# A change to a kernel

A Trainium2 kernel in Tile. Each change is traced through the code before it is run; then its result is given, and at the end why.

## The inputs

From the reference program:

~~~python
D_MODEL = 1024
BATCH = 1
SEQ = 256
DEPTH = 1
PLE_DIM = 256
EPS = 1e-6
SSD_HEADS = 16
SSD_HEAD_DIM = 64
SSD_INNER = SSD_HEADS * SSD_HEAD_DIM
SSD_GROUPS = 2
SSD_STATE = 64
SSD_CONV = 4
SSD_CHUNK = 128
SSD_CONV_CH = SSD_INNER + 2 * SSD_GROUPS * SSD_STATE
ATT_HEADS = 16
ATT_HEAD_DIM = 64
ATT_INNER = ATT_HEADS * ATT_HEAD_DIM
MOBA_BLOCK = 256
MOBA_TOPK = 3
MOBA_QCHUNK = 16
ROPE_THETA = 10000.0
IN_SPLITS = (SSD_INNER, SSD_CONV_CH, SSD_HEADS, ATT_INNER, ATT_INNER, ATT_INNER, D_MODEL, D_MODEL)
IN_WIDTH = 7440
N_GROUPS = 4
EXPERTS_PER_GROUP = 8
TOPK_IN_GROUP = 2
D_EXPERT = 256
kernel_name = "hybrid_ssd_moba_hiermoe_block"
~~~

The reference program's inputs, by name, type and shape:

~~~text
x: float32 [1, 256, 1024]
p: float32 [1, 1, 256, 256]
positions: int32 [1, 256]
attn_norm_w: float32 [1, 1024]
w_in: float32 [1, 1024, 7440]
conv_w: float32 [1, 4, 1280]
conv_b: float32 [1, 1280]
dt_bias: float32 [1, 16]
a_log: float32 [1, 16]
d_skip: float32 [1, 16]
ssd_norm_w: float32 [1, 1024]
w_ssd_out: float32 [1, 1024, 1024]
w_attn_out: float32 [1, 1024, 1024]
w_out: float32 [1, 1024, 1024]
moe_norm_w: float32 [1, 1024]
w_router_group: float32 [1, 1024, 4]
b_router_group: float32 [1, 4]
w_router_expert: float32 [1, 1024, 32]
b_router_expert: float32 [1, 32]
w_exp_gate: float32 [1, 4, 8, 1024, 256]
w_exp_up: float32 [1, 4, 8, 1024, 256]
w_exp_down: float32 [1, 4, 8, 256, 1024]
ple_norm_w: float32 [1, 1024]
w_ple: float32 [1, 256, 1024]
w_ple_gate: float32 [1, 1024, 1024]
final_norm_w: float32 [1024]
~~~

## The kernel

This version passes the check below. Parts that the changes do not touch are left out, as marked.

~~~python
from collections import deque
import numpy as np
import concourse.bass as bass
import concourse.tile as tile
from concourse import mybir
from concourse.bass import ds
F32 = mybir.dt.float32
F32R = mybir.dt.float32r
BF16 = mybir.dt.bfloat16
I32 = mybir.dt.int32
U32 = mybir.dt.uint32
AF = mybir.ActivationFunctionType
OP = mybir.AluOpType
AX = mybir.AxisListType
ET = mybir.EngineType
PSUM = bass.MemoryType.PSUM
DRAM = bass.MemoryType.DRAM
P = 128
D = 1024
S = 256
NT = S // P
NK = D // P
NE = 32
CAP = 32
PREFETCH = {171: 5, 100: 2, 170: 1, 130: 3, 108: 1, 155: 5}
SPLIT_AHEAD = 2
SPLIT_UNTIL = 56
LOAD_AHEAD = 4
LOAD_UNTIL = 26
NPRE = 22
FIRST = 1
SCORES_FIRST = 200
NT1 = ((6, 0), (7, 0))
OUT_ACT = 384
GU_ORDER = {(7, 1): ((0, 1, 2), (3,))}
EARLY_SPLITS = 5
SPLIT_FIRST = 260
PLE_AT = 72
EMBED_AT = 6
MAXOV = 16
EPS = 1e-6
NPAGE = 24
NQUART = 4
BIG = -1.0e30
MAGIC = 12582912.0
IN_CHUNKS = (
# ... lines 47 to 52 left out
def columns(widths):
    at, o = {}, 0
    for n, w in widths:
        at[n] = (o, w)
        o += w
    return at, o
CST, CSTW = columns((("slot1", 32), ("io32", 32), ("gid", 32), ("io16", 16), ("eid", 1), ("r32", 8)))
PAR, PARW = columns((("mnw", 8), ("pnw", 8), ("br", 36), ("even", 8)))
EARLY, EARLYW = columns((("triu", 128), ("zero", 128), ("cmask", 128), ("ones", 128), ("invf", 32),
                         ("cw", 40), ("cb", 10), ("snw", 8), ("dskip", 8), ("alog", 16), ("dtb", 16)))
CSAW = EARLY["cw"][0]
def two_over_pi_parts():
# ... lines 65 to 69 left out
    for _ in range(6):
# ... lines 71 to 74 left out
        e -= 11
    return parts
def split_row_blocks(w, cols):
    out = []
    for c0, cw in cols:
        for h in range(2):
            out.append(w[h * 512:(h + 1) * 512, c0:c0 + cw].reshape(4, P, cw).transpose(1, 0, 2).reshape(-1))
    return np.concatenate(out)
def rows_apart(w):
    e, r, c = w.shape
    return np.ascontiguousarray(w.reshape(e, r // P, P, c).transpose(0, 2, 1, 3)).reshape(e, r, c)
def feature_cols(v):
    return v.reshape(-1, P).T
def lay_out(a):
    half = [(0, 512), (512, 512)]
    c = np.zeros((P, CSTW), np.float32)
    ca = np.zeros((P, CSAW), np.float32)
    i = np.arange(P)
    def put(n, v):
        m, d = (CST, c) if n in CST else (EARLY, ca)
        d[:, m[n][0]:m[n][0] + m[n][1]] = v
    put("triu", i[:, None] <= i[None, :])
    put("ones", 1.0)
    put("cmask", np.where(i[None, :] <= i[:, None], 0.0, BIG))
    put("invf", 10000.0 ** (-np.arange(32) / 32))
    put("slot1", np.arange(1, 33))
    put("io32", np.arange(32))
    put("gid", np.arange(32) // 8)
    put("io16", np.arange(16))
    put("eid", i[:, None])
    put("r32", CAP * np.arange(1, 9))
    f = lambda n: np.asarray(a[n])[0]
    every = lambda v: np.broadcast_to(v, (P, len(v)))
    par = np.concatenate([
        feature_cols(f("moe_norm_w")),
        feature_cols(f("ple_norm_w")),
        every(np.concatenate([f("b_router_group"), f("b_router_expert")])),
        np.zeros((P, 8), np.float32),
    ], axis=1)
    par1 = np.concatenate([
        np.concatenate([feature_cols(f("conv_w")[t]) for t in range(4)], axis=1),
        feature_cols(f("conv_b")),
        feature_cols(f("ssd_norm_w")),
        feature_cols(np.repeat(f("d_skip"), 64)),
        every(f("a_log")),
        every(f("dt_bias")),
    ], axis=1)
    wr = np.concatenate([f("w_router_group"), f("w_router_expert")], axis=1)
    return {
        "ident": np.eye(P, dtype=np.float32),
        "cst": c,
        "rank_c": np.concatenate([i[:, None] < i[None, :], np.ones((P, P))], axis=1).astype(mybir.dt.np(BF16)),
        "csa": ca,
        "par": np.ascontiguousarray(par),
        "par1": np.ascontiguousarray(par1),
        "x": np.asarray(a["x"])[0],
        "p": np.asarray(a["p"])[0, 0],
        "pos": np.ascontiguousarray(np.asarray(a["positions"])[0].reshape(NT, P).T),
        "anw": f("attn_norm_w")[None],
        "fnw": np.asarray(a["final_norm_w"])[None],
        "wr": np.ascontiguousarray(wr.reshape(NK, P, 36).transpose(1, 0, 2)),
        "w_in": split_row_blocks(f("w_in"), [(c0, cw) for _, c0, cw in IN_CHUNKS]),
        "w_so": split_row_blocks(f("w_ssd_out"), half),
        "w_ao": split_row_blocks(f("w_attn_out"), half),
        "w_o": split_row_blocks(f("w_out"), half),
        "w_pg": split_row_blocks(f("w_ple_gate"), half),
        "w_ple": f("w_ple"),
        "w_g": rows_apart(f("w_exp_gate").reshape(NE, D, 256)),
        "w_u": rows_apart(f("w_exp_up").reshape(NE, D, 256)),
        "w_d": rows_apart(f("w_exp_down").reshape(NE, 256, D)),
    }
def build(tc, nc, A, out):
    from contextlib import ExitStack
    with ExitStack() as ctx:
        ctx.enter_context(tc.manual_schedule(engines={ET.SP}))
        emit(ctx, tc, nc, A, out)
def emit(ctx, tc, nc, A, out):
    V, SC, PE, G, SP = nc.vector, nc.scalar, nc.tensor, nc.gpsimd, nc.sync
    kp = ctx.enter_context(tc.tile_pool(name="keep", bufs=1))
    sm = ctx.enter_context(tc.tile_pool(name="small", bufs=2))
    pgp = ctx.enter_context(tc.tile_pool(name="pages", bufs=NPAGE))
    qp = ctx.enter_context(tc.tile_pool(name="quarter", bufs=NQUART))
    psp = ctx.enter_context(tc.tile_pool(name="psum", bufs=1, space=PSUM))
    drp = ctx.enter_context(tc.tile_pool(name="dram", bufs=1, space=DRAM))
    def pg(shape, name, dt=F32):
        return pgp.tile([P] + shape, dt, tag="pg", name=name)
    def qt(shape, name, dt=F32):
        return qp.tile([P] + shape, dt, tag="qt", name=name)
    def acc(name, n=2):
        return [psp.tile([P, 512], F32, tag="acc", name=f"{name}_{i}", bufs=4) for i in range(n)]
    def ps1(shape, name, parts=P, dt=F32):
        return psp.tile([parts] + shape, dt, tag="s", name=name, bufs=2)
    def ps2(shape, name, parts=P, dt=F32):
        return psp.tile([parts] + shape, dt, tag="pt", name=name, bufs=1)
    def ps3(shape, name, parts=P):
        return psp.tile([parts] + shape, F32, tag="o", name=name, bufs=1)
    mm = lambda o, l, r, start, stop: PE.matmul(o, l, r, start=start, stop=stop, skip_group_check=True)
    def mmh(o, l, r, start, stop):
        with tc.high_priority(offset=FIRST):
            mm(o, l, r, start, stop)
    def late(f):
        return lambda *a, **k: tc.keep_in_program_order(f(*a, **k))
    cst = kp.tile([P, CSTW], F32, name="cst")
    par = kp.tile([P, PARW], F32, name="par")
    C = lambda n: cst[:, CST[n][0]:CST[n][0] + CST[n][1]]
    R = lambda n: par[:, PAR[n][0]:PAR[n][0] + PAR[n][1]]
    x_sb = pg([NT, D], "x_sb")
    early = pg([2048], "early")
    E_ = lambda n: early[:, EARLY[n][0]:EARLY[n][0] + EARLY[n][1]]
    eo = [EARLYW]
    def et(shape, parts=P):
        n = int(np.prod(shape))
        a = early[0:parts, eo[0]:eo[0] + n]
        eo[0] += n
        assert eo[0] <= 2048
        if len(shape) == 1:
            return a
        names = "abcd"[:len(shape)]
        return a.rearrange(f"p ({' '.join(names)}) -> p {' '.join(names)}", **dict(zip(names, shape)))
    xn = pg([NT, D], "xn")
    spread = lambda n: bass.AP(tensor=A[n].tensor, offset=A[n].offset, ap=[[0, P], [1, D]])
    ident = kp.tile([P, P], F32, name="ident")
# ... lines 197 to 215 left out
    def w_load(b):
        n, h, src, off, cw = blocks[b]
        t = pg([4, cw], f"wr{b}")
        raws[b] = t
        tf = t.rearrange("p k c -> p (k c)")
        for o, n in ((0, 2 * cw), (2 * cw, 2 * cw)) if b == 0 else ((0, 4 * cw),):
            SP.dma_start(tf[:, o:o + n], bass.AP(tensor=A[src].tensor, offset=A[src].offset + off + o,
                                                 ap=[[4 * cw, P], [1, n]]))
            if b == 0 and o == 0:
                SP.dma_start(x_sb[:, 1, :], A["x"][P:2 * P, :])
    def split(hi, lo, raw, pieces, scales=None):
        n = raw.shape[1]
        if scales is not None:
            for i in range(n):
                sc = scales[:, i:i + 1]
                SC.activation(hi[:, i], raw[:, i], AF.Copy, scale=sc)
                V.scalar_tensor_tensor(lo[:, i], raw[:, i], sc, hi[:, i].bitcast(F32), op0=OP.mult, op1=OP.subtract)
            return
        st = n // pieces
        for i in range(pieces):
            split_rows(hi, lo, raw, slice(i * st, (i + 1) * st))
    def split_rows(hi, lo, raw, s):
        SC.copy(hi[:, s], raw[:, s])
        V.tensor_tensor(lo[:, s], raw[:, s], hi[:, s].bitcast(F32), op=OP.subtract)
    def w_split(b):
        cw = blocks[b][4]
        his[b], los[b] = pg([4, cw], f"wh{b}", F32R), pg([4, cw], f"wl{b}", F32R)
        with tc.high_priority(offset=SPLIT_FIRST if b > 2 else 1):
            split(his[b], los[b], raws.pop(b), 2)
    w_load(0)
    w_load(1)
    pos_i = kp.tile([P, NT], I32, name="pos_i")
    SP.dma_start(pos_i, A["pos"])
    rank_c = kp.tile([P, 2 * P], BF16, name="rank_c")
# ... lines 250 to 254 left out
    mhalf = kp.tile([P, 4], F32, name="mhalf")
    G.memset(mhalf, -0.5)
    def rms_inv(ss, n, scale, eps, name, E=V):
        v = sm.tile([P, n], F32, name="v" + name, tag="rv")
        r = sm.tile([P, n], F32, name="r" + name, tag="rr")
        E.tensor_scalar(v, ss, scale, eps, op0=OP.mult, op1=OP.add)
        G.tensor_tensor(r, v, mhalf[:, 0:n], op=OP.pow)
        return r
    hT_hi, hT_lo = pg([NK, S], "hT_hi", F32R), pg([NK, S], "hT_lo", F32R)
    inv1 = {}
    def norm_factor(t):
        if t == 0:
            ss = sm.tile([P, 2], F32, name="ss0")
# ... lines 268 to 270 left out
            tot = sm.tile([P, 1], F32, name="tot0")
            V.tensor_tensor(tot, ss[:, 0:1], ss[:, 1:2], op=OP.add)
        else:
# ... lines 274 to 276 left out
            tot = sm.tile([P, 1], F32, name="tot1")
            SC.activation(pg([D], "sq1"), x_sb[:, t, :], AF.Square, accum_out=tot)
        inv1[t] = rms_inv(tot, 1, 1.0 / D, EPS, f"a{t}")
    def norm_scale(t):
        for j in range(2):
            s = slice(512 * j, 512 * j + 512)
            if t:
                SC.activation(xn[:, t, s], xn[:, t, s], AF.Copy, scale=inv1[t])
            else:
                V.scalar_tensor_tensor(xn[:, t, s], x_sb[:, t, s], inv1[t], anb[:, s], op0=OP.mult, op1=OP.mult)
    def norm_transpose(t, j, between=lambda: None):
        ts_ = slice(t * P, (t + 1) * P)
        pt = ps1([4, P], f"hTp{t}{j}")
        for k4 in range(4):
            k = 4 * j + k4
            PE.transpose(pt[:, k4, :], xn[:, t, k * P:(k + 1) * P], ident)
        between()
        ks = slice(4 * j, 4 * j + 4)
        SC.copy(hT_hi[:, ks, ts_], pt)
        V.tensor_tensor(hT_lo[:, ks, ts_], pt, hT_hi[:, ks, ts_].bitcast(F32), op=OP.subtract)
    start = tc.manual_schedule(engines={ET.PE, ET.Activation, ET.DVE})
    start.__enter__()
    def row_splits(b):
        his[b], los[b] = (pg([4, blocks[b][4]], f"w{i}{b}", F32R) for i in "hl")
        rows = iter(range(4))
        def some_rows():
            i = next(rows)
            split_rows(his[b], los[b], raws[b], slice(i, i + 1))
            if i == 3:
                raws.pop(b)
        return some_rows
# ... lines 308 to 316 left out
    CW = lambda tap, f: cwh[:, tap * 10 + f:tap * 10 + f + 1]
    CB = lambda f: cwh[:, 40 + f:41 + f]
    trig = {}
    def emit_trig():
        W = NT * 32
# ... lines 322 to 327 left out
        posf = sm.tile([P, NT], F32, name="posf", tag="posf")
# ... lines 329 to 336 left out
        V.tensor_scalar(rd, pr, MAGIC, MAGIC, op0=OP.add, op1=OP.subtract)
        V.tensor_tensor(pr, pr, rd, op=OP.subtract)
# ... lines 339 to 341 left out
        V.tensor_scalar(r2, q, MAGIC, MAGIC, op0=OP.add, op1=OP.subtract)
        V.tensor_tensor(q, q, r2, op=OP.subtract)
# ... lines 344 to 346 left out
        for i, dst in enumerate((cs, sn)):
# ... lines 348 to 351 left out
    T = {}
# ... lines 353 to 394 left out
    def ensure(b, ahead=None):
        if ahead is None:
            ahead = SPLIT_AHEAD if b < SPLIT_UNTIL else 1
        while splitted[0] <= min(b + ahead, len(blocks) - 1):
            while loaded[0] <= min(splitted[0] + (LOAD_AHEAD if b < LOAD_UNTIL else 1), len(blocks) - 1):
                w_load(loaded[0])
                loaded[0] += 1
            w_split(splitted[0])
            splitted[0] += 1
    def conv_silu(ps, raw, u, f0, nf, name):
        for i in range(nf // 2):
            SC.copy(raw[:, 2 * i:2 * i + 2], ps[i])
        for f in range(nf):
            SC.activation(u[:, f, :], ps[f // 2][:, f % 2, :], AF.Identity, scale=CW(3, f0 + f), bias=CB(f0 + f))
        for f in range(nf):
            for d in (1, 2, 3):
                V.scalar_tensor_tensor(u[:, f, d:S], raw[:, f, 0:S - d], CW(3 - d, f0 + f), u[:, f, d:S],
                                       op0=OP.mult, op1=OP.add)
        SC.activation(raw, u, AF.Tanh)
        V.scalar_tensor_tensor(u, raw, 1.0, u, op0=OP.add, op1=OP.mult)
    def ev_bc():
        ssd_s = pg([4, 512], "ssd_s")
        T["ssd_s"] = ssd_s
        raw = ssd_s[:, 0].rearrange("p (f s) -> p f s", f=2)
        T["bc"] = ssd_s[:, 1].rearrange("p (f s) -> p f s", f=2)
        conv_silu(T.pop("ps_bc"), raw, T["bc"], 8, 2, "bc")
    def ev_x(c):
        if c == 0:
            T["xraw"] = pg([NK, S], "xraw")
            T["xs"] = pg([NK, S], "xsT")
        s = slice(4 * c, 4 * c + 4)
        conv_silu(T.pop(f"ps_x{c}"), T["xraw"][:, s], T["xs"][:, s], 4 * c, 4, f"x{c}")
        if c == 1:
            T.pop("xraw")
# ... lines 429 to 446 left out
    def ev_z(c):
        ps = T.pop(f"ps_z{c}")
        if c == 0:
            T["gz"] = pg([NK, S], "gz")
        for i in range(2):
            g = T["gz"][:, 4 * c + 2 * i:4 * c + 2 * i + 2]
            SC.activation(g, ps[i], AF.Tanh, scale=0.5)
            V.scalar_tensor_tensor(g, g, 1.0, ps[i], op0=OP.add, op1=OP.mult)
    def ev_g(n, c):
        ps = T.pop(f"ps_{n}{c}")
        if c == 0:
            T["t" + n] = pg([NK, S], "t" + n)
        for i in range(2):
            SC.activation(T["t" + n][:, 4 * c + 2 * i:4 * c + 2 * i + 2], ps[i], AF.Tanh, scale=0.5)
# ... lines 461 to 466 left out
        SC.activation(u, ab, AF.Exp, scale=-1.0)
        V.tensor_scalar(d, u, 2.0, None, op0=OP.add)
        V.reciprocal(d, d)
        V.tensor_tensor(s, u, d, op=OP.mult)
        V.tensor_tensor(z, s, s, op=OP.mult)
# ... lines 472 to 474 left out
        V.scalar_tensor_tensor(q, q, 2.0, s, op0=OP.add, op1=OP.mult)
# ... lines 476 to 482 left out
    def ssd():
# ... lines 484 to 501 left out
        scr = drp.tile([16, NT, P], F32, name="scr")
        SP.dma_start(scr, acT)
        LT = []
# ... lines 505 to 534 left out
        XC = pg([NT, D], "XC")
# ... lines 536 to 557 left out
        for _ in range(4):
# ... lines 559 to 579 left out
    def ssd_norm():
# ... lines 581 to 591 left out
        sc_ = sm.tile([P, 4], F32, name="ssqc", bufs=1)
        V.tensor_copy(sc_.rearrange("p (g t) -> p g t", g=2), pss[:, :, :, 0])
        inv = rms_inv(sc_, 4, 1.0 / 512, 4 * EPS, "ssd")
        for _ in range(3):
# ... lines 596 to 612 left out
        dst = pg([NK, S], f"rT{w}")
# ... lines 614 to 634 left out
    def attention():
# ... lines 636 to 638 left out
        def scores(f):
# ... lines 640 to 649 left out
            m, nm, su = (sm.tile([P, 4], F32, name=f"{n}{f}", tag=n, bufs=3) for n in ("m", "nm", "su"))
# ... lines 651 to 667 left out
        def trans(h):
            pt = ps2([3, P], f"eT{h}")
            for j in range(3):
                PE.transpose(pt[:, j, :], ex[h][:, j * P:(j + 1) * P], ident)
            (SC.copy if h % 2 else V.tensor_copy)(ex[h].rearrange("p (a b) -> p a b", a=3), pt)
        def pv(f):
            o = ps3([S], f"o{f}")
            for j in range(2):
                for hh in (1, 0):
                    h = 2 * f + hh
                    r = (0, S) if j == 0 else (S, 3 * P)
                    i = mm(o[64 * hh:64 * hh + 64, j * P:S], v[:, j, 64 * h:64 * h + 64], ex[h][:, r[0]:r[1]],
                           j == 0, j == 1)
                    if (j, hh) != (0, 1):
                        tc.keep_in_program_order(i)
            del ex[2 * f], ex[2 * f + 1]
            SC.copy(OT_hi[:, f, :], o)
            V.tensor_tensor(OT_lo[:, f, :], o, OT_hi[:, f, :].bitcast(F32), op=OP.subtract)
        for f in range(9):
# ... lines 687 to 697 left out
        T["OT_hi"], T["OT_lo"] = OT_hi, OT_lo
    EW = {}
    PG_ORDER = [(0, 0), (0, 1), (1, 0), (1, 1)]
    pgraw, tail = [], {}
    nload = [0]
    def expert_load(e, w):
        if w == "d":
            t = pg([2, D], f"wd{e}")
            SP.dma_start(t, A["w_d"][e].rearrange("(p c) d -> p c d", c=2))
        else:
            t = pg([NK, 256], f"w{w}{e}")
            SP.dma_start(t, A["w_" + w][e].rearrange("(p k) f -> p k f", k=NK))
        EW[w, e] = t
    def ple_load():
        tail["wple"] = pg([2, D], "wple")
        SP.dma_start(tail["wple"], A["w_ple"].rearrange("(k p) d -> p k d", p=P))
    def rows_load():
        page = pg([D + 2 * NT * 256], "rows")
        tail["pin"] = page[:, 0:NT * 256].rearrange("p (t f) -> p t f", t=NT)
        SP.dma_start(tail["pin"], A["p"].rearrange("(t p) f -> p t f", p=P))
        tail["fnw"] = page[:, NT * 256:NT * 256 + D]
        tail["pT"] = page[:, NT * 256 + D:].rearrange("p (k s) -> p k s", k=2)
        SP.dma_start(tail["fnw"], spread("fnw"))
    def ple_gate_load(kh, c):
        raw = pg([4, 512], f"pgr{kh}{c}")
        SP.dma_start(raw.rearrange("p k c -> p (k c)"),
                     bass.AP(tensor=A["w_pg"].tensor, offset=A["w_pg"].offset + (2 * c + kh) * P * 2048,
                             ap=[[2048, P], [1, 2048]]))
        pgraw.append(raw)
    queue = deque((expert_load, 4 * q + j, w) for q in range(NE // 4) for w in "gud" for j in range(4))
    queue.insert(PLE_AT, (ple_load,))
    queue.insert(PLE_AT, (rows_load,))
    queue.extend((ple_gate_load, kh, c) for kh, c in PG_ORDER)
    def prefetch(n):
        for _ in range(min(n, len(queue))):
            f, *a = queue.popleft()
            f(*a)
            nload[0] += 1
    sides = deque()
    def step(n=1):
        for _ in range(n):
            while sides:
                try:
                    next(sides[0])
                    break
                except StopIteration:
                    sides.popleft()
    step_no = [0]
    PRE = PREFETCH
    def tick():
        step()
        step_no[0] += 1
        prefetch(PRE.get(step_no[0], 0))
    def run(gen):
        for _ in gen:
            tick()
    b = 0
    T["dtv"] = kp.tile([P, NT, 16], F32, name="dtv")
# ... lines 756 to 817 left out
    V.tensor_tensor(wrw[:, :, 0:36], wrw[:, :, 0:36], R("mnw")[:, :, None].to_broadcast([P, NK, 36]), op=OP.mult)
# ... lines 819 to 842 left out
    lg = kp.tile([P, NT, 40], F32, name="lg")
    G.memset(lg[:, :, 4:8], BIG)
    mk = kp.tile([P, NT, NE], BF16, name="mk")
    comb = kp.tile([P, NT, NE], F32, name="comb")
    rk1 = kp.tile([P, NT, NE], F32, name="rk1")
    fac = kp.tile([P, NT, 2], F32, name="fac")
    nov_i = kp.tile([1, 1], I32, name="nov")
    def tn(shape, name, dt=F32, bufs=2):
        return sm.tile([P] + shape, dt, name=name, tag=name.rstrip("01"), bufs=bufs)
    half = lambda c: slice(512 * c, 512 * c + 512)
    ssm = [kp.tile([P, 2 + t], F32, name=f"ssm{t}") for t in range(NT)]
    xmT, plg, invm, top = {}, {}, {}, {}
    def x_mid(t, a, n):
        s = slice(a, a + n)
        V.scalar_tensor_tensor(x_sb[:, t, s], psos[t, a][:, 0:n], 0.5, x_sb[:, t, s],
                               op0=OP.mult, op1=OP.add)
    def x_square(t, a, n, i):
        SC.activation(qt([n], f"sqm{t}{i}"), x_sb[:, t, a:a + n], AF.Square, accum_out=ssm[t][:, i:i + 1])
    def x_trans(t, k0, n):
        pt = ps1([n, P], f"xmT{t}{k0}")
        for i in range(n):
            PE.transpose(pt[:, i, :], x_sb[:, t, (k0 + i) * P:(k0 + i + 1) * P], ident)
        xT = qt([n, P], f"xmTs{t}{k0}")
        SC.copy(xT, pt)
        for i in range(n):
            xmT[t, k0 + i] = xT[:, i]
    def x_logits(t, ks):
        if ks[0] == 0:
            plg[t] = (ps2 if t else ps3)([64], f"plg{t}")
        for k in ks:
            mm(plg[t], xmT.pop((t, k)), wrw[:, k, :], k == 0, k == NK - 1)
    def x_inv(t):
        sst = tn([1], f"sst{t}")
        V.tensor_reduce(sst, ssm[t], axis=AX.X, op=OP.add)
        invm[t] = rms_inv(sst, 1, 1.0 / D, EPS, f"m{t}")
    def x_fac(t):
        V.tensor_scalar(fac[:, t, 0:1], invm[t], 0.5, None, op0=OP.mult)
        V.scalar_tensor_tensor(fac[:, t, 1:2], invm[t], 0.5, invm[t], op0=OP.mult, op1=OP.mult)
# ... lines 881 to 904 left out
    def rank(t):
        prk = (ps2 if t else ps3)([NE], f"prk{t}")
        if t:
            mm(prk, onesb, mk[:, 0, :], True, False)
        mm(prk, trisb, mk[:, t, :], t == 0, True)
        V.scalar_tensor_tensor(rk1[:, t, :], prk, 1.0, mk[:, t, :], op0=OP.add, op1=OP.mult)
    def combine(t):
        g8, e8, oh1, oh2 = top[t]
        ng = tn([1], f"ng{t}")
        V.tensor_scalar(ng, g8[:, 0:1], -1.0, None, op0=OP.mult)
        d2 = tn([1], f"dd{t}")
        V.tensor_tensor(d2, e8[:, 1:2], e8[:, 0:1], op=OP.subtract)
        ge, gs = tn([4], f"ge{t}"), tn([1], f"gs{t}")
        SC.activation(ge, lg[:, t, 0:4], AF.Exp, bias=ng, accum_out=gs)
        SC.activation(d2, d2, AF.Exp)
        yield
        V.tensor_tensor(oh2, mk[:, t, :], oh1, op=OP.subtract)
        yield
        x_fac(t)
        yield
        V.scalar_tensor_tensor(gs, d2, 1.0, gs, op0=OP.add, op1=OP.mult)
        yield
        V.reciprocal(gs, gs)
        V.scalar_tensor_tensor(oh2, oh2, d2, oh1, op0=OP.mult, op1=OP.add)
        yield
        V.tensor_scalar(comb[:, t, :], oh2, gs, None, op0=OP.mult)
    def weave(*gens):
        gens = list(gens)
        while gens:
            for g in list(gens):
                try:
                    next(g)
                except StopIteration:
                    gens.remove(g)
    def count_rounds():
# ... lines 940 to 949 left out
        for _ in range(4):
            yield
        V.tensor_reduce(total, pm, axis=AX.X, op=OP.add)
        yield
        V.tensor_copy(nov_i, total)
        yield
    def select(sel, q, t):
        V.tensor_tensor(sel[:, t], rk1[:, t, 4 * q:4 * q + 4, None].to_broadcast([P, 4, CAP]),
                        C("slot1")[:, None, :].to_broadcast([P, 4, CAP]), op=OP.is_equal)
    def new_sel(q):
        return sm.tile([P, NT, 4, CAP], F32, name=f"sel{q}", tag="sel", bufs=2)
    def flat(sel, t):
        return sel[:, t].rearrange("p e c -> p (e c)")
    def gather_tiles(n, name):
        return [a[:, 0:4 * n].rearrange("p (k n) -> p k n", k=4) for a in acc("gat" + name)]
    def gather_mm(pgts, t, rhs):
        for k in range(NK):
            mm(pgts[k // 4][:, k % 4, :], x_sb[:, t, k * P:(k + 1) * P], rhs, t + k % 4 == 0, t == NT - 1)
    def gather_out(dst, pgts, ks, E):
        k, n = ks[0], len(ks)
        o = pgts[k // 4][:, k % 4:k % 4 + n]
        if E is V:
            V.tensor_tensor(dst[:, k:k + n, :], o, R("mnw")[:, k:k + n, None].to_broadcast(list(o.shape)), op=OP.mult)
        else:
            for i in range(n):
                SC.activation(dst[:, k + i, :], o[:, i], AF.Copy, scale=R("mnw")[:, k + i:k + i + 1])
    hTg = {}
    middle = tc.manual_schedule(engines={ET.PE, ET.Activation, ET.DVE, ET.Pool})
    middle.__enter__()
    ensure(b + 2), ensure(b + 3)
    out_proj(1, 0, 0, 512, range(4))
    x_mid(0, 0, 512)
# ... lines 982 to 990 left out
    out_proj(1, 1, 0, 512, (2, 3))
    his.pop(b + 2), los.pop(b + 2)
    x_logits(0, range(8))
    x_mid(1, 0, 512)
    x_square(1, 0, 512, 0)
    first = choose(0)
    for _ in range(5):
# ... lines 998 to 1005 left out
    out_proj(1, 1, 768, 256, (2, 3))
    his.pop(b + 3), los.pop(b + 3)
    mT = None
    x_mid(1, 768, 256)
# ... lines 1010 to 1014 left out
    x_logits(1, range(3, 8))
    sel = new_sel(0)
    select(sel, 0, 0)
    weave(choose(1))
    pgts = gather_tiles(P, "0")
    gather_mm(pgts, 0, flat(sel, 0))
    rank(1)
    select(sel, 0, 1)
    hT0 = pg([NK, 256], "hTg0")
    gather_mm(pgts, 1, flat(sel, 1))
    weave(combine(0))
    for k in (0, 4):
        gather_out(hT0[:, :, 0:P], pgts, (k, k + 1), V)
        gather_out(hT0[:, :, 0:P], pgts, (k + 2, k + 3), SC)
    hTg[0], hTg["page"] = (hT0[:, :, 0:P], sel), hT0
    weave(combine(1))
    prefetch(NPRE - nload[0])
    middle.__exit__(None, None, None)
    for _ in count_rounds():
        pass
    pgts = psos = wrw = None
    def gather(dst, rhs_of, n, name, E=V):
        pgts = gather_tiles(n, name)
        for t in range(NT):
            gather_mm(pgts, t, rhs_of(t))
        gather_out(dst, pgts, range(4), V)
        gather_out(dst, pgts, range(4, 8), E)
    def gather_quad(q):
        if q % 2 == 0:
            hTg["page"] = pg([NK, 256], f"hTg{q}")
        g, sel = hTg["page"][:, :, P * (q % 2):P * (q % 2) + P], new_sel(q)
        for t in range(NT):
            select(sel, q, t)
        gather(g, lambda t: flat(sel, t), P, str(q), SC)
        hTg[q] = g, sel
    def factors(sel, n, name):
        pf = ps3([2], "pf" + name, parts=n)
        for t in range(NT):
            mm(pf, sel(t), fac[:, t, :], t == 0, t == NT - 1)
        f = sm.tile([P, 2], F32, name="f" + name, tag="f", bufs=2)
        V.tensor_copy(f[0:n], pf)
        return f
    def hidden(pgu, f, n, name, filler=lambda: None):
        hq = qt([512], "hq" + name)
        hd = hq[:, 0:256]
        SC.activation(hd[0:n], pgu[:, 0:256], AF.Tanh, scale=f[0:n, 0:1])
        V.scalar_tensor_tensor(hd[0:n], hd[0:n], 1.0, pgu[:, 0:256], op0=OP.add, op1=OP.mult)
        V.scalar_tensor_tensor(hd[0:n], hd[0:n], f[0:n, 1:2], pgu[:, 256:512], op0=OP.mult, op1=OP.mult)
        filler()
        pt = ps2([2, n], "hdT" + name)
        for c in range(2):
            PE.transpose(pt[:, c, :], hd[0:n, c * P:(c + 1) * P], ident[0:n, 0:n])
        hT = hq[:, 256:512].rearrange("p (c n) -> p c n", c=2)
        SC.copy(hT[:, :, 0:n], pt)
        return hT
    def weights_T(sq, sw, n, name):
        pw = ps2([NT, P], "swT" + name, parts=n)
        for t in range(NT):
            PE.transpose(pw[:, t, :], sq[:, t * n:(t + 1) * n], ident)
        sw = sw.rearrange("p (t n) -> p t n", t=NT)
        SC.copy(sw[0:n], pw)
        return sw
    ys = []
    def scatter(sw, y, n, name):
        before = ys[0] if ys else x_sb
        if not ys:
            ys.append(pg([NT, D], "y_sb"))
        for t in range(NT):
            for c, po in enumerate(acc(f"sca{name}{t}")):
                s = slice(512 * c, 512 * c + 512)
                mm(po, sw[0:n, t, :], y[c][0:n], True, True)
                V.tensor_tensor(ys[0][:, t, s], before[:, t, s], po, op=OP.add)
    def combine_weights(q, sel):
        sq = qt([512], f"selw{q}")
        for t in range(NT):
            V.tensor_tensor(sq[:, t * P:(t + 1) * P].rearrange("p (e c) -> p e c", e=4), sel[:, t],
                            comb[:, t, 4 * q:4 * q + 4, None].to_broadcast([P, 4, CAP]), op=OP.mult)
        sw = weights_T(sq, sq[:, 256:512], P, str(q))
        return sw, factors(lambda t: flat(sel, t), P, str(q))
    def down(q, js, py, hT):
        for c in range(2):
            for n in range(2):
                for j in js:
                    mm(py[n][32 * j:32 * j + 32, :], hT[:, c, 32 * j:32 * j + 32],
                       EW["d", 4 * q + j][:, c, 512 * n:512 * n + 512], c == 0, c == 1)
        for j in js:
            EW.pop(("d", 4 * q + j))
    def quad(q, filler=lambda: None):
        if q:
            gather_quad(q)
        g, sel = hTg.pop(q)
        if q % 2:
            hTg.pop("page")
        es = range(4 * q, 4 * q + 4)
        pgu = ps1([512], f"gu{q}")
        for i, w in enumerate("gu"):
            if (q, i) == (7, 1):
                sw, f = combine_weights(q, sel)
            for js in GU_ORDER.get((q, i), ((0, 1, 2, 3),)):
                for k in range(NK):
                    for j in js:
                        mm(pgu[32 * j:32 * j + 32, 256 * i:256 * i + 256], g[:, k, 32 * j:32 * j + 32],
                           EW[w, 4 * q + j][:, k, :], k == 0, k == NK - 1)
                for j in js:
                    EW.pop((w, 4 * q + j))
                prefetch(len(js) - (q == 0 and i == 1))
        if q < 7:
            sw, f = combine_weights(q, sel)
        hT = hidden(pgu, f, P, str(q), filler)
        if q == 7:
            return sw, hT
        py = acc(f"py{q}")
        down(q, range(4), py, hT)
        prefetch(4)
        y = [qt([512], f"ye{q}{c}") for c in range(2)]
        for c in range(2):
            (V.tensor_copy if c else SC.copy)(y[c], py[c])
        scatter(sw, y, P, str(q))
    def overflow_rounds():
        nov = nc.values_load(nov_i, min_val=0, max_val=MAXOV - 1,
                             skip_runtime_bounds_check_because="512 choices fill at most 15 rounds beyond the first")
        with tc.For_i(0, nov, 1) as it:
            work = qt([512], "owork")
            pc = ps2([1], "ocnt", parts=NE)
            for t in range(NT):
# ... lines 1140 to 1154 left out
            V.tensor_tensor(oh, C("io16")[0:NE, None, :].to_broadcast([NE, 8, MAXOV]),
                            posr[:, :, None].to_broadcast([NE, 8, MAXOV]), op=OP.is_equal)
            V.tensor_tensor(oh, oh, ind[:, :, None].to_broadcast([NE, 8, MAXOV]), op=OP.mult)
            rhs, rhsb = work[0:NE, 16:16 + 2 * MAXOV], work[0:NE, 48:48 + MAXOV].bitcast(BF16)
            V.tensor_reduce(rhs[:, 0:MAXOV], oh.rearrange("p r i -> p i r"), axis=AX.X, op=OP.add)
            V.tensor_scalar(rhs[:, 0:MAXOV], rhs[:, 0:MAXOV], C("eid")[0:NE], None, op0=OP.mult)
            V.tensor_tensor(oh, oh, C("r32")[0:NE, :, None].to_broadcast([NE, 8, MAXOV]), op=OP.mult)
            V.tensor_reduce(rhs[:, MAXOV:2 * MAXOV], oh.rearrange("p r i -> p i r"), axis=AX.X, op=OP.add)
            V.tensor_copy(rhsb, rhs)
# ... lines 1164 to 1168 left out
            V.tensor_copy(lsi, pl[0:1, :])
            e = nc.values_load(lsi[0:1, ds(it, 1)], engines=[ET.SP, ET.DVE], min_val=0, max_val=NE - 1,
                               skip_runtime_bounds_check_because="an index of an expert")
            cur = sm.tile([P, NT, 2], F32, name="ocur", bufs=1)
            off = sm.tile([P, 1], F32, name="ooff", bufs=1)
            V.tensor_copy(off, lst[:, ds(it + MAXOV, 1)])
            V.tensor_copy(cur[:, :, 0:1], rk1[:, :, ds(e, 1)])
            V.tensor_copy(cur[:, :, 1:2], comb[:, :, ds(e, 1)])
            so = work[:, 128:128 + NT * CAP].rearrange("p (t c) -> p t c", t=NT)
            slots = work[:, 96:96 + CAP]
            V.tensor_scalar(slots, C("slot1"), off, None, op0=OP.add)
            for t in range(NT):
                V.tensor_scalar(so[:, t], slots, cur[:, t, 0:1], None, op0=OP.is_equal)
                V.tensor_scalar(work[:, 192 + t * CAP:192 + (t + 1) * CAP], so[:, t], cur[:, t, 1:2], None, op0=OP.mult)
            g = qt([NK, CAP], "ohTg")
            gather(g, lambda t: so[:, t], CAP, "o")
            pgu = ps1([512], "guo", parts=CAP)
            for i, w in enumerate(("w_g", "w_u")):
                for k2 in range(0, NK, 2):
                    ow = qt([2, 256], f"o{w}{k2}")
                    SP.dma_start(ow, A[w][ds(e, 1)].rearrange("a (p k) f -> p (a k) f", k=NK)[:, k2:k2 + 2, :])
                    for k in range(2):
                        mm(pgu[:, 256 * i:256 * i + 256], g[:, k2 + k, :], ow[:, k, :], k2 + k == 0, k2 + k == NK - 1)
            g = ow = None
            sw = weights_T(work[:, 192:192 + NT * CAP], work[:, 256:512], CAP, "o")
            f = factors(lambda t: so[:, t], CAP, "o")
            hT = hidden(pgu, f, CAP, "o")
            for n in range(2):
                s = slice(512 * n, 512 * n + 512)
                py = ps1([512], f"pyo{n}", parts=CAP)
                for c in range(2):
                    ow = qt([512], f"owd{n}{c}")
                    SP.dma_start(ow, A["w_d"][ds(e, 1)].rearrange("a (p c) d -> p (a c) d", c=2)[:, c, s])
                    mm(py, hT[:, c, 0:CAP], ow, c == 0, c == 1)
                ow = None
                y = qt([512], f"yo{n}")
                SC.copy(y[0:CAP], py)
                for t in range(NT):
                    po = acc(f"scao{n}{t}", 1)[0]
                    mm(po, sw[0:CAP, t, :], y[0:CAP], True, True)
                    V.tensor_tensor(ys[0][:, t, s], ys[0][:, t, s], po, op=OP.add)
    half = lambda c: slice(512 * c, 512 * c + 512)
    pe_ = {}
    def embed():
        pin, wple, pT = tail["pin"], tail.pop("wple"), tail["pT"]
        ppt = ps2([2, S], "ppT")
        for k in range(2):
            for t in range(NT):
                PE.transpose(ppt[:, k, t * P:(t + 1) * P], pin[:, t, k * P:(k + 1) * P], ident)
        SC.copy(pT, ppt)
        pe_[0] = pg([NT, D], "pemb")
        for t in range(NT):
            for c in range(2):
                pp = acc(f"pp{t}{c}", 1)[0]
                for k in range(2):
                    mm(pp, pT[:, k, t * P:(t + 1) * P], wple[:, k, half(c)], k == 0, k == 1)
                SC.activation(pe_[0][:, t, half(c)], pp, AF.Copy, scale=0.5)
    for q in range(7):
        if q == EMBED_AT:
            embed()
        quad(q)
    while len(queue) > 2:
        prefetch(1)
    y_sb = ys[0]
    pe_ = pe_[0]
    end = tc.manual_schedule(engines={ET.PE, ET.Activation, ET.DVE, ET.Pool})
    end.__enter__()
    po = {}
    def scatter7(t, c):
        po[t, c] = acc(f"sca7{t}{c}", 1)[0]
        mm(po[t, c], sw[:, t, :], y[c], True, True)
    def add7(t, c):
        V.tensor_tensor(y_sb[:, t, half(c)], y_sb[:, t, half(c)], po.pop((t, c)), op=OP.add)
    x3_hi, x3_lo = pg([NK, S], "x3_hi", F32R), pg([NK, S], "x3_lo", F32R)
    def x3_T(t, j):
        pt = ps1([4, P], f"x3T{t}{j}")
        for k4 in range(4):
            k = 4 * j + k4
            PE.transpose(pt[:, k4, :], y_sb[:, t, k * P:(k + 1) * P], ident)
        d = (slice(None), slice(4 * j, 4 * j + 4), slice(t * P, (t + 1) * P))
        return d, pt
    def x3_out(d, pt):
        SC.copy(x3_hi[d], pt)
        V.tensor_tensor(x3_lo[d], pt, x3_hi[d].bitcast(F32), op=OP.subtract)
    gw = {}
    def gate_hi(kh, c, rows):
        if (kh, c) not in gw:
            gw[kh, c] = [pg([4, 512], f"pg{i}{kh}{c}", F32R) for i in "hl"]
        raw = pgraw[PG_ORDER.index((kh, c))]
        for i in rows:
            SC.activation(gw[kh, c][0][:, i], raw[:, i], AF.Copy, scale=R("pnw")[:, 4 * kh + i:4 * kh + i + 1])
    def gate_lo(kh, c, rows):
        hi, lo = gw[kh, c]
        raw = pgraw[PG_ORDER.index((kh, c))]
        for i in rows:
            sc = R("pnw")[:, 4 * kh + i:4 * kh + i + 1]
            V.scalar_tensor_tensor(lo[:, i], raw[:, i], sc, hi[:, i].bitcast(F32), op0=OP.mult, op1=OP.subtract)
    def gate_rows(kh, c, rows):
        gate_hi(kh, c, rows)
        gate_lo(kh, c, rows)
    pgate = {}
    def ple_gate(t, a, n, kh, passes=((0, 1, 2),)):
        if (t, a) not in pgate:
            pgate[t, a] = acc(f"pgate{t}{a}", 1)[0] if a < 768 else ps3([512], "pgateq")
        o = pgate[t, a][:, 0:n]
        ts_, s = slice(t * P, (t + 1) * P), slice(a % 512, a % 512 + n)
        hi, lo = gw[kh, a // 512]
        for ps in passes:
            for k4 in range(4):
                k = 4 * kh + k4
                for p in ps:
                    mm(o, (x3_lo if p == 1 else x3_hi)[:, k, ts_], (lo if p == 2 else hi)[:, k4, s],
                       k == p == 0, k == NK - 1 and p == 2)
    inv3 = {}
    def inverse3(t):
        ss = tn([1], f"ss3{t}")
        SC.activation(junk[:, t], y_sb[:, t, :], AF.Square, accum_out=ss)
        inv = rms_inv(ss, 1, 1.0 / D, EPS, f"p{t}")
        inv3[t] = tn([1], f"hinv{t}")
        V.tensor_scalar(inv3[t], inv, 0.5, None, op0=OP.mult)
    fnw = tail["fnw"]
    fin, ssf, fac3 = {}, {}, {}
    def gated(t, a, n):
        if t not in fin:
            fin[t], ssf[t] = pg([2, D], f"fin{t}"), []
        SC.activation(fin[t][:, 0, a:a + n], pgate[t, a][:, 0:n], AF.Tanh, scale=inv3[t])
    def add_gated(t, a, n, between=lambda: None):
        s = slice(a, a + n)
        th = fin[t][:, 0, s]
        V.scalar_tensor_tensor(th, th, 1.0, pe_[:, t, s], op0=OP.add, op1=OP.mult)
        between()
        V.tensor_tensor(y_sb[:, t, s], y_sb[:, t, s], th, op=OP.add)
    def squares(t, a, n):
        s = slice(a, a + n)
        ssf[t].append(tn([1], f"ssf{t}{a}", F32, 1))
        SC.activation(fin[t][:, 0, s], y_sb[:, t, s], AF.Square, accum_out=ssf[t][-1])
    def mean_square(t, i):
        u = tn([1], f"vf{t}{i}")
        V.tensor_scalar(u, ssf[t][i], 1.0 / D, fac3[t] if i else EPS, op0=OP.mult, op1=OP.add)
        fac3[t] = u
    def out_factor(t):
        r = tn([1], f"rf{t}")
        G.tensor_tensor(r, fac3[t], mhalf[:, 0:1], op=OP.pow)
        return r
    def times_fnw(t, a, n, E):
        s = slice(a, a + n)
        E.tensor_tensor(fin[t][:, 1, s], y_sb[:, t, s], fnw[:, s], op=OP.mult)
    def put_out(t, inv):
        for s in (slice(0, OUT_ACT), slice(OUT_ACT, D)):
            o = fin[t][:, 0, s]
            if s.start:
                V.tensor_scalar(o, fin[t][:, 1, s], inv, None, op0=OP.mult)
            else:
                SC.activation(o, fin[t][:, 1, s], AF.Copy, scale=inv)
            SP.dma_start(out[t * P:(t + 1) * P, s], o)
    sw, hT = quad(7)
    py = acc("py7")
    down(7, (0, 1, 2), py, hT)
    down(7, (3,), py, hT)
    hT = None
    y = [qt([512], f"ye7{c}") for c in range(2)]
    SC.copy(y[0], py[0])
    V.tensor_copy(y[1], py[1])
    for c in range(2):
        for t in range(NT):
            scatter7(t, c)
            add7(t, c)
    gate_hi(0, 0, range(4))
    end.__exit__(None, None, None)
    sw = y = None
    overflow_rounds()
    prefetch(2)
    end = tc.manual_schedule(engines={ET.PE, ET.Activation, ET.DVE, ET.Pool})
    end.__enter__()
    d00 = x3_T(0, 0)
    d10 = x3_T(1, 0)
    x3_out(*d00)
    gate_lo(0, 0, (0, 1))
# ... lines 1347 to 1394 left out
def kernel(**inputs):
    import concourse.bacc as bacc
    from concourse.bass_utils import run_bass_kernel_spmd
    nc = bacc.Bacc("TRN2", target_bir_lowering=False, num_devices=1)
    arrays = lay_out(inputs)
    aps = {n: nc.dram_tensor("in_" + n, v.shape, mybir.dt.from_np(v.dtype), kind="ExternalInput").ap()
           for n, v in arrays.items()}
    out = nc.dram_tensor("out", (S, D), F32, kind="ExternalOutput").ap()
    with tile.TileContext(nc, schedule_with_timeline_sim=True) as tc:
        build(tc, nc, aps, out)
    r = run_bass_kernel_spmd(nc, [{"in_" + n: np.ascontiguousarray(v) for n, v in arrays.items()}], core_ids=[0])
    return r.results[0]["out"].reshape(1, S, D)
~~~

## The check

Each version is built for the chip and then run in the instruction-level simulator with its race detector on. The run must end, and the outputs must be finite and agree with the reference within bounds. A version can fail by a data race, a semaphore race, a deadlock, NaN or inf, wrong values, a read of memory that it has not written, or a refusal by the build. The simulator fills memory that was never written with NaN and refuses most reads of bytes that still belong to an earlier tile. Tile gives a tile its slot at its first write; tiles of one tag take their slots in the order in which the code first writes them, while other ready work may be reordered; a deadlock over slots is found when the kernel is built. The race detector takes semaphore waits and drains, with what follows from them, as order. Queue order serves between TensorE's matmuls and transposes, except in the row-tile case below; on another engine it does not order a compute instruction's write after an earlier compute instruction's read, whatever the distance. It also counts as data races, when nothing orders them, two engines on one PSUM bank and 32-partition quadrant, reads included; two matmuls from different row tiles of one tiling mode into one bank and quadrant; and two Pool instructions in which different Q7 cores both read or both write the same 16 partitions, the cores being counted from each operand's start partition. A wait on an engine's compute instruction covers its earlier compute instructions. Most reads of SBUF or PSUM bytes last written under another tensor's name are refused, padding included.

## Change 1, to the kernel above

~~~diff
--- before.py
+++ after.py
@@ -22,12 +22,12 @@
 NK = D // P
 NE = 32
 CAP = 32
-PREFETCH = {171: 5, 100: 2, 170: 1, 130: 3, 108: 1, 155: 5}
+PREFETCH = {100: 2, 108: 1, 130: 4, 140: 2, 150: 2, 158: 1, 168: 1, 170: 1, 171: 5}
 SPLIT_AHEAD = 2
-SPLIT_UNTIL = 56
+SPLIT_UNTIL = 32
 LOAD_AHEAD = 4
 LOAD_UNTIL = 26
-NPRE = 22
+NPRE = 23
 FIRST = 1
 SCORES_FIRST = 200
 NT1 = ((6, 0), (7, 0))
@@ -85,6 +85,9 @@
     return np.ascontiguousarray(w.reshape(e, r // P, P, c).transpose(0, 2, 1, 3)).reshape(e, r, c)
 def feature_cols(v):
     return v.reshape(-1, P).T
+def halves_apart(w):
+    e, r, c = w.shape
+    return np.ascontiguousarray(w.reshape(e, 2, P, 2, c // 2).transpose(0, 2, 3, 1, 4)).reshape(e, 2 * r, c // 2)
 def lay_out(a):
     half = [(0, 512), (512, 512)]
     c = np.zeros((P, CSTW), np.float32)
@@ -141,7 +144,7 @@
         "w_ple": f("w_ple"),
         "w_g": rows_apart(f("w_exp_gate").reshape(NE, D, 256)),
         "w_u": rows_apart(f("w_exp_up").reshape(NE, D, 256)),
-        "w_d": rows_apart(f("w_exp_down").reshape(NE, 256, D)),
+        "w_d": halves_apart(f("w_exp_down").reshape(NE, 256, D)),
     }
 def build(tc, nc, A, out):
     from contextlib import ExitStack
@@ -701,13 +704,15 @@
     pgraw, tail = [], {}
     nload = [0]
     def expert_load(e, w):
-        if w == "d":
-            t = pg([2, D], f"wd{e}")
-            SP.dma_start(t, A["w_d"][e].rearrange("(p c) d -> p c d", c=2))
+        if w[0] == "d":
+            if w != "d1":
+                EW["d", e] = pg([4, 512], f"wd{e}")
+            r = slice(2 * int(w[1]), 2 * int(w[1]) + 2) if w[1:] else slice(0, 4)
+            SP.dma_start(EW["d", e][:, r], A["w_d"][e].rearrange("(p r) d -> p r d", r=4)[:, r])
         else:
             t = pg([NK, 256], f"w{w}{e}")
             SP.dma_start(t, A["w_" + w][e].rearrange("(p k) f -> p k f", k=NK))
-        EW[w, e] = t
+            EW[w, e] = t
     def ple_load():
         tail["wple"] = pg([2, D], "wple")
         SP.dma_start(tail["wple"], A["w_ple"].rearrange("(k p) d -> p k d", p=P))
@@ -725,9 +730,12 @@
                              ap=[[2048, P], [1, 2048]]))
         pgraw.append(raw)
     queue = deque((expert_load, 4 * q + j, w) for q in range(NE // 4) for w in "gud" for j in range(4))
+    for _ in range(4):
+        queue.pop()
+    queue.extend((expert_load, NE - 4 + j, w) for w in ("d0", "d1") for j in range(4))
     queue.insert(PLE_AT, (ple_load,))
     queue.insert(PLE_AT, (rows_load,))
-    queue.extend((ple_gate_load, kh, c) for kh, c in PG_ORDER)
+    queue.extend((ple_gate_load, kh, c) for kh, c in PG_ORDER[:2])
     def prefetch(n):
         for _ in range(min(n, len(queue))):
             f, *a = queue.popleft()
@@ -969,10 +977,10 @@
         k, n = ks[0], len(ks)
         o = pgts[k // 4][:, k % 4:k % 4 + n]
         if E is V:
-            V.tensor_tensor(dst[:, k:k + n, :], o, R("mnw")[:, k:k + n, None].to_broadcast(list(o.shape)), op=OP.mult)
+            V.tensor_tensor(dst(k, k + n), o, R("mnw")[:, k:k + n, None].to_broadcast(list(o.shape)), op=OP.mult)
         else:
             for i in range(n):
-                SC.activation(dst[:, k + i, :], o[:, i], AF.Copy, scale=R("mnw")[:, k + i:k + i + 1])
+                SC.activation(dst(k + i, k + i + 1)[:, 0], o[:, i], AF.Copy, scale=R("mnw")[:, k + i:k + i + 1])
     hTg = {}
     middle = tc.manual_schedule(engines={ET.PE, ET.Activation, ET.DVE, ET.Pool})
     middle.__enter__()
@@ -1020,13 +1028,13 @@
     gather_mm(pgts, 0, flat(sel, 0))
     rank(1)
     select(sel, 0, 1)
-    hT0 = pg([NK, 256], "hTg0")
+    hT0 = [qt([4, P], f"hTg0{i}") for i in range(2)]
     gather_mm(pgts, 1, flat(sel, 1))
     weave(combine(0))
     for k in (0, 4):
-        gather_out(hT0[:, :, 0:P], pgts, (k, k + 1), V)
-        gather_out(hT0[:, :, 0:P], pgts, (k + 2, k + 3), SC)
-    hTg[0], hTg["page"] = (hT0[:, :, 0:P], sel), hT0
+        gather_out(lambda a, b: hT0[a // 4][:, a % 4:a % 4 + b - a], pgts, (k, k + 1), V)
+        gather_out(lambda a, b: hT0[a // 4][:, a % 4:a % 4 + b - a], pgts, (k + 2, k + 3), SC)
+    hTg[0] = (lambda k: hT0[k // 4][:, k % 4]), sel
     weave(combine(1))
     prefetch(NPRE - nload[0])
     middle.__exit__(None, None, None)
@@ -1040,13 +1048,13 @@
         gather_out(dst, pgts, range(4), V)
         gather_out(dst, pgts, range(4, 8), E)
     def gather_quad(q):
-        if q % 2 == 0:
+        if q == 1 or q % 2 == 0:
             hTg["page"] = pg([NK, 256], f"hTg{q}")
         g, sel = hTg["page"][:, :, P * (q % 2):P * (q % 2) + P], new_sel(q)
         for t in range(NT):
             select(sel, q, t)
-        gather(g, lambda t: flat(sel, t), P, str(q), SC)
-        hTg[q] = g, sel
+        gather(lambda a, b: g[:, a:b], lambda t: flat(sel, t), P, str(q), SC)
+        hTg[q] = (lambda k: g[:, k]), sel
     def factors(sel, n, name):
         pf = ps3([2], "pf" + name, parts=n)
         for t in range(NT):
@@ -1091,14 +1099,14 @@
                             comb[:, t, 4 * q:4 * q + 4, None].to_broadcast([P, 4, CAP]), op=OP.mult)
         sw = weights_T(sq, sq[:, 256:512], P, str(q))
         return sw, factors(lambda t: flat(sel, t), P, str(q))
-    def down(q, js, py, hT):
+    def down(q, n, py, hT):
         for c in range(2):
-            for n in range(2):
-                for j in js:
-                    mm(py[n][32 * j:32 * j + 32, :], hT[:, c, 32 * j:32 * j + 32],
-                       EW["d", 4 * q + j][:, c, 512 * n:512 * n + 512], c == 0, c == 1)
-        for j in js:
-            EW.pop(("d", 4 * q + j))
+            for j in range(4):
+                mm(py[n][32 * j:32 * j + 32, :], hT[:, c, 32 * j:32 * j + 32],
+                   EW["d", 4 * q + j][:, 2 * n + c, :], c == 0, c == 1)
+        if n:
+            for j in range(4):
+                EW.pop(("d", 4 * q + j))
     def quad(q, filler=lambda: None):
         if q:
             gather_quad(q)
@@ -1113,18 +1121,21 @@
             for js in GU_ORDER.get((q, i), ((0, 1, 2, 3),)):
                 for k in range(NK):
                     for j in js:
-                        mm(pgu[32 * j:32 * j + 32, 256 * i:256 * i + 256], g[:, k, 32 * j:32 * j + 32],
+                        mm(pgu[32 * j:32 * j + 32, 256 * i:256 * i + 256], g(k)[:, 32 * j:32 * j + 32],
                            EW[w, 4 * q + j][:, k, :], k == 0, k == NK - 1)
                 for j in js:
                     EW.pop((w, 4 * q + j))
                 prefetch(len(js) - (q == 0 and i == 1))
+        if q == 0:
+            g = None
+            hT0.clear()
         if q < 7:
             sw, f = combine_weights(q, sel)
         hT = hidden(pgu, f, P, str(q), filler)
         if q == 7:
             return sw, hT
         py = acc(f"py{q}")
-        down(q, range(4), py, hT)
+        down(q, 0, py, hT), down(q, 1, py, hT)
         prefetch(4)
         y = [qt([512], f"ye{q}{c}") for c in range(2)]
         for c in range(2):
@@ -1181,7 +1192,7 @@
                 V.tensor_scalar(so[:, t], slots, cur[:, t, 0:1], None, op0=OP.is_equal)
                 V.tensor_scalar(work[:, 192 + t * CAP:192 + (t + 1) * CAP], so[:, t], cur[:, t, 1:2], None, op0=OP.mult)
             g = qt([NK, CAP], "ohTg")
-            gather(g, lambda t: so[:, t], CAP, "o")
+            gather(lambda a, b: g[:, a:b], lambda t: so[:, t], CAP, "o")
             pgu = ps1([512], "guo", parts=CAP)
             for i, w in enumerate(("w_g", "w_u")):
                 for k2 in range(0, NK, 2):
@@ -1198,7 +1209,7 @@
                 py = ps1([512], f"pyo{n}", parts=CAP)
                 for c in range(2):
                     ow = qt([512], f"owd{n}{c}")
-                    SP.dma_start(ow, A["w_d"][ds(e, 1)].rearrange("a (p c) d -> p (a c) d", c=2)[:, c, s])
+                    SP.dma_start(ow, A["w_d"][ds(e, 1)].rearrange("a (p r) d -> p (a r) d", r=4)[:, 2 * n + c, :])
                     mm(py, hT[:, c, 0:CAP], ow, c == 0, c == 1)
                 ow = None
                 y = qt([512], f"yo{n}")
@@ -1227,7 +1238,7 @@
         if q == EMBED_AT:
             embed()
         quad(q)
-    while len(queue) > 2:
+    while queue:
         prefetch(1)
     y_sb = ys[0]
     pe_ = pe_[0]
@@ -1323,21 +1334,19 @@
             SP.dma_start(out[t * P:(t + 1) * P, s], o)
     sw, hT = quad(7)
     py = acc("py7")
-    down(7, (0, 1, 2), py, hT)
-    down(7, (3,), py, hT)
-    hT = None
     y = [qt([512], f"ye7{c}") for c in range(2)]
-    SC.copy(y[0], py[0])
-    V.tensor_copy(y[1], py[1])
     for c in range(2):
+        down(7, c, py, hT)
+        (V.tensor_copy if c else SC.copy)(y[c], py[c])
         for t in range(NT):
             scatter7(t, c)
             add7(t, c)
+    hT = None
     gate_hi(0, 0, range(4))
     end.__exit__(None, None, None)
     sw = y = None
     overflow_rounds()
-    prefetch(2)
+    ple_gate_load(*PG_ORDER[2]), ple_gate_load(*PG_ORDER[3])
     end = tc.manual_schedule(engines={ET.PE, ET.Activation, ET.DVE, ET.Pool})
     end.__enter__()
     d00 = x3_T(0, 0)
~~~

### Trace

1. The hunks in the diff's order.
 - Constants: `PREFETCH` is re-timed, `SPLIT_UNTIL` goes from 56 to 32, `NPRE` from 22 to 23. `NPAGE = 24` and `NQUART = 4` stay. Tag "pg".
 - `halves_apart` lays out `w_d` as [32, 512, 512].
 - `expert_load`: a down tile becomes `pg([4, 512])`; "d0"/"d1" load halves of one tile.
 - `queue`: the last four "d" entries become four "d0" and four "d1"; two ple gate loads leave the queue.
 - `gather_out` takes a function `dst(a, b)`.
 - `hT0` becomes two `qt([4, P])` tiles instead of one page; `hTg[0]` holds a lambda and no page.
 - `gather_quad`: `if q == 1 or q % 2 == 0:` allocates a page.
 - `down` runs by output half n; `quad` calls `g(k)` and drops `hT0` at q == 0.
 - Overflow: the new `gather` form and the new `w_d` indexing.
 - The end: `while queue`, quad 7 by halves, and two direct `ple_gate_load` calls after the overflow rounds.

2. Layout of `w_d`. `w.reshape(e, 2, P, 2, c // 2).transpose(0, 2, 3, 1, 4)` gives axes e, p, n, c, 512, so row p*4 + 2n + c holds hidden row c*128 + p and output columns 512n to 512n+511. `down` reads `EW["d", 4 * q + j][:, 2 * n + c, :]`, with r = 4 rows per partition. For n=1, c=0 that is row 2: hidden units 0..127, columns 512..1023, which is right. The overflow read `[:, 2 * n + c, :]` matches. A half load "d0" takes rows 0..1 (n=0) and "d1" rows 2..3 (n=1). Layout holds.

3. The new operands. `dst(k, k + n)` for k=2, n=2 gives `hT0[0][:, 2:4]`, and for k=6 gives `hT0[1][:, 2:4]`; no range crosses a tile. For the ScalarE form, `dst(k + i, k + i + 1)[:, 0]` is [P, 128]. `g(k)[:, 32 * j:32 * j + 32]` is [128, 32]. These are fp32 SBUF operands like the previous ones, and ScalarE and VectorE may read PSUM and write SBUF. Nothing illegal is seen.

4. Quarter slots: can `hT0` starve them? Each tile is 512 fp32, the usual quarter size. The transient `xT` and square tiles go before. In quad 0 both `hT0` tiles are released when the gate and up matmuls finish reading them, and none of those reads waits for a later quarter tile; `selw0`, `hq0`, `ye00` and `ye01` make four. `hTg.pop(q)` has already removed the dict's reference. The demand never exceeds four at a point where the holder depends on the later one.

5. Page slots at the end of the middle section. Before the change, `prefetch(NPRE - nload[0])` brought the loads to 22, and with `x_sb` and the page `hTg0` that makes 24, exactly `NPAGE`. After it, loads reach 23, and with `x_sb` that is 24 again. The visible `PREFETCH` sum is 2+1+4+2+2+1+1+1+5 = 19, so the top-up applies; any unseen extra prefetch could only leave at least 23 loads. `wrw`, whose allocation is left out, is not read again and does not matter to what follows.

6. Pages through quad 0, entry by entry (the first 34 queue entries are all whole expert tiles, since `PLE_AT` is 72).
 - Gate, i=0: four "g" tiles popped, `prefetch(4)`: 23 loads.
 - Up, i=1: four popped, `prefetch(len(js) - (q == 0 and i == 1))` = 3: 22 loads. With `x_sb`: 23 pages.
 - `down(q, 0, ...)`, `down(q, 1, ...)`: the second pops four "d" tiles, 18 loads; then `prefetch(4)`: 22 loads. With `x_sb`: 23.
 - `scatter` runs `ys.append(pg([NT, D], "y_sb"))`: 24 pages.
 Loads issued are 23+4+3+4 = 34 and 12 have been consumed, so 22 remain: twelve of quad 1, eight gate and up tiles of quad 2, and two of its down tiles.

7. Is there a page for quad 1? `quad(1)` begins with `gather_quad(1)`, where `q == 1` now runs `hTg["page"] = pg([NK, 256], f"hTg{q}")`. That would be the 25th live page: 22 weights, `x_sb`, `y_sb`, `hTg1`. Could one of the others be released first? `x_sb` is read by `gather_mm` in every quad through 7, and by this very gather. `y_sb` is accumulated into until the end. The 22 weight tiles stay in `EW` until matmuls read them, and the first to be read are quad 1's "g" tiles, in `mm(..., g(k)[...], EW[w, 4 * q + j][:, k, :], ...)`, whose operand `g(k)` is `hTg1`. So the release of any page waits for a read of `hTg1`, and the first write of `hTg1` waits for a release.

8. Could order rescue it? Tiles of one tag get their slots in the order in which the code first writes them. The last four quad-0 prefetch loads and `y_sb` precede `hTg1` in the code, so none of them can be postponed behind it; they take the slots that quad 0's weights free. No schedule leaves a slot. The count check against the earlier version: there the same point held 21 loads, `x_sb`, `y_sb` and the shared page `hTg0`, 24 in all, and quad 1 allocated no page because it used the upper half of that one. Quad 2 then took the page that quad 1 returned. That agrees with `NPAGE`, so the count is consistent with the version that ran.

9. The remaining places. In quad 7, the "d1" entries allocate no page and write only rows 2..3 of the tile that "d0" created; `down(7, 1, ...)` reads them and program order has both loads first, `while queue: prefetch(1)` preceding `quad(7)`. `pgraw` gets entries 0 and 1 from the queue and 2 and 3 from the direct calls, in `PG_ORDER`, so `pgraw[PG_ORDER.index(...)]` still resolves. `py` halves sit in separate "acc" tiles, and with `sca7` outputs use the four buffers in rotation: `py[0]`, `py[1]`, then two scatter tiles, with adds releasing each. No further fault appears. The tick timing of `PREFETCH` against the left-out projection and attention bodies cannot be settled from the printed lines.

10. Weighing. The page cycle at `hTg1` is certain on every schedule: 25 pages are needed out of 24 and each release depends on the missing one. It is met while the kernel is built, before any data moves, so it comes ahead of anything in the simulator. The forecast is a deadlock over slots of tag "pg", found by the build.

Verdict before the run: it deadlocks (chance of passing: 4 in 100).

### Result

The version deadlocked.

~~~text
DeadlockException: Deadlock detected!
Tile hTg1_3376 (needed by I-3398, InstTensorTensor from kernel.py::980) is waiting for a slot of tag 'pg' of pool 'pages' (bufs=24); all of that tag's slots are held by wd4_3215, wd5_3217, wd6_3219, wd7_3267, wd8_3355, wd9_3357, wg10_3273, wg11_3307, wg4_2936, wg5_2950, wg6_2975, wg7_2977, wg8_3269, wg9_3271, wu10_3351, wu11_3353, wu4_2979, wu5_2981, wu6_2983, wu7_3213, wu8_3309, wu9_3311, x_sb_76, y_sb_3363.
Tile sel4_3886 (needed by I-3887, InstTensorTensor from kernel.py::965) is waiting for a slot of tag 'sel' of pool 'small' (bufs=2); all of that tag's slots are held by sel2_3547, sel3_3716.
Tile f3_3833 (needed by I-3834, InstTensorCopy from kernel.py::1063) is waiting for a slot of tag 'f' of pool 'small' (bufs=2); all of that tag's slots are held by f1_3494, f2_3664.
If the tiles on a line above must be live at the same time, raise bufs= for their tag or give some of them another tag.
  line 1412, in kernel: with tile.TileContext(nc, schedule_with_timeline_sim=True) as tc:
~~~

## Trying a fix

Steps 6 to 8 found it: the `pg` line's 24 holders are `x_sb`, `y_sb` and 22 weight tiles, through `wd9`, while `hTg1` waits. The `sel4` and `f3` lines are stalled followers. Quad 0 must load one fewer; trimming its last `prefetch(4)` preserves `NPRE = 23`.

~~~diff
--- before.py
+++ after.py
@@ -1137,5 +1137,5 @@
         py = acc(f"py{q}")
         down(q, 0, py, hT), down(q, 1, py, hT)
-        prefetch(4)
+        prefetch(4 - (q == 0))
         y = [qt([512], f"ye{q}{c}") for c in range(2)]
         for c in range(2):
~~~

Quad 0 ends with 33 loads issued and 12 consumed: 21 weights, `x_sb`, `y_sb` and `hTg1` make 24. Later quads exchange twelve for twelve; before quad 6, 93 loads leave room for `pemb`, then `hTg6`. The `d1` entries take no page, and the queue empties in quad 6. No later slot excess is counted. The remaining risk is a hidden fault in the half loads or in left-out code. Chance of passing: 88 in 100.

The patched version passed the check.

The patched version passed, which confirms that 24 pages suffice and shows no second fault; it was not run on a chip. The patch cures the fault and gives up one early load, that of `wd9`, now left to quad 1. "Quad 0 must load one fewer" is too strong: `NPRE = 22` gives the same count. "Later quads exchange twelve for twelve" fails at quad 6, where only 11 queue entries remain.

## Why change 1 failed

The rule that decides comes from the message: a tile waits while every slot of its tag is held, so a page that must be written before any weight can be freed has to fit beside everything already loaded. The passing kernel kept within that because quad 1 used the upper half of quad 0's page, and its top-up stopped at 22 loads.

On a chip. The build stops while the instructions are being ordered, so no program exists and nothing reaches a chip.

The trace in hindsight. The forecast was right, by the right cause. Steps 6 and 7 decided it, and step 8's recount of the passing kernel also holds. One detail of step 9 is false: it puts `py[1]` before the first two scatter tiles in tag "acc", but a tile gets its slot at its first write, and `py[1]` is first written in `down(7, 1, py, hT)`, after `scatter7(0, 0)` and `scatter7(1, 0)`; the verdict does not rest on it. Step 5 sets `wrw` aside on an allocation that is left out, and step 9 leaves the `PREFETCH` timing open. The patched version keeps both, together with the new `w_d` layout, the quarter-slot use and the half loads, so the check finds no fault in them.

To carry over. When a change gives a tile its own slot or raises a prefetch count on a tag, count the tag's live tiles at each later first write, including the prefetches still unread. If every slot is held, look for a holder that can be released without the waiting tile; the build deadlocks when there is none.
